# A change to a kernel

A Trainium2 kernel in Tile. Each change is traced through the code before it is run; then its result is given, and at the end why.

## The inputs

From the reference program:

~~~python
D_MODEL = 2048
BATCH = 1
SEQ = 256
DEPTH = 2
N_MIXERS = 2
N_MLA_LAYERS = (DEPTH + 1) // 2
N_SSM_LAYERS = DEPTH // 2
D_FF = 4 * D_MODEL
RMS_EPS = 1e-6
MLA_HEADS = 16
QK_NOPE_DIM = 128
QK_ROPE_DIM = 64
QK_HEAD_DIM = QK_NOPE_DIM + QK_ROPE_DIM
V_HEAD_DIM = 128
Q_LORA_RANK = 512
KV_LORA_RANK = 512
MLA_IN_DIM = Q_LORA_RANK + KV_LORA_RANK + QK_ROPE_DIM
ROPE_THETA = 10000.0
Q_BLOCK = 128
SSM_EXPAND = 2
SSM_D_INNER = SSM_EXPAND * D_MODEL
SSM_HEAD_DIM = 64
SSM_HEADS = SSM_D_INNER // SSM_HEAD_DIM
SSM_GROUPS = 8
SSM_HEADS_PER_GROUP = SSM_HEADS // SSM_GROUPS
SSM_STATE = 128
SSM_CONV_WIDTH = 4
SSM_CHUNK = 256
SSM_CONV_DIM = SSM_D_INNER + 2 * SSM_GROUPS * SSM_STATE
SSM_IN_DIM = SSM_D_INNER + SSM_CONV_DIM + SSM_HEADS
kernel_name = "hybrid_mla_mamba2_sqrelu_trunk"
~~~

The reference program's inputs, by name, type and shape:

~~~text
x: float32 [1, 256, 2048]
positions: int32 [1, 256]
mix_norm_g: float32 [2, 2048]
mlp_norm_g: float32 [2, 2048]
mlp_w_in: float32 [2, 2048, 8192]
mlp_w_out: float32 [2, 8192, 2048]
mla_w_in: float32 [1, 2048, 1088]
mla_q_norm_g: float32 [1, 512]
mla_w_uq: float32 [1, 512, 3072]
mla_kv_norm_g: float32 [1, 512]
mla_w_ukv: float32 [1, 512, 4096]
mla_qk_norm_q: float32 [1, 192]
mla_qk_norm_k: float32 [1, 192]
mla_w_o: float32 [1, 2048, 2048]
ssm_w_in: float32 [1, 2048, 10304]
ssm_conv_w: float32 [1, 4, 6144]
ssm_conv_b: float32 [1, 6144]
ssm_dt_bias: float32 [1, 64]
ssm_a_log: float32 [1, 64]
ssm_d: float32 [1, 64]
ssm_norm_g: float32 [1, 4096]
ssm_w_out: float32 [1, 4096, 2048]
~~~

## The kernel

This version passes the check below. Parts that the changes do not touch are left out, as marked.

~~~python
import math
from contextlib import ExitStack
import numpy as np
import concourse.bacc as bacc
import concourse.bass as bass
import concourse.tile as tile
from concourse import bass_utils, mybir
F32 = mybir.dt.float32
F32R = mybir.dt.float32r
I32 = mybir.dt.int32
AF = mybir.ActivationFunctionType
ALU = mybir.AluOpType
AX = mybir.AxisListType
PSUM = bass.MemoryType.PSUM
P = 128
S = 256
D = 2048
FF = 8192
EPS = 1e-6
HEADS = 16
UNITS = 8
HD = 192
GROUPS = 8
SCALE = HD ** -0.5
NEG = -1.0e30
LEAST = -3.0e38
MAGIC = 12582912.0
C_ID, C_G0, C_GQ, C_GK, C_MQ, C_TRI, C_SEL = 0, 128, 144, 336, 528, 656, 784
C_INV, C_DTB, C_ALOG, C_CW, C_CB, C_DSK, C_END = 848, 880, 944, 1008, 1200, 1248, 1312
def inv_two_pi_parts():
    from fractions import Fraction
    pi = Fraction(3141592653589793238462643383279502884197169399375105820974944592307816406286, 10 ** 75)
    rest, parts = 1 / (2 * pi), []
    for _ in range(5):
        e = math.floor(math.log2(float(rest)))
        step = Fraction(2) ** (e - 11)
        part = (rest / step).__floor__() * step
        parts.append(float(part))
        rest -= part
    return parts
class Unit:
    def __init__(self, key, nk, n, loads, make):
        self.key, self.nk, self.n, self.loads, self.make = key, nk, n, loads, make
class Load:
    def __init__(self, pool, src):
        self.pool, self.src, self.tile = pool, src, None
class Flow:
    def __init__(self, nc, pools, seq, ahead):
        self.nc, self.pools, self.ahead = nc, pools, ahead
        self.units = [u for entry in seq for u in entry(self)]
        self.loaded, self.done, self.at = 0, 0, 0
        self.split = {}
    def fetch(self, ld, cuts=None, beside=None):
        n = ld.src.shape[-1]
        ld.tile = self.pools[ld.pool].tile([P, 1024], F32, tag=ld.pool, name=f"w{ld.pool}{self.loaded}")
        for o, z in cuts or ((0, n),):
            if cuts:
                beside()
            self.nc.sync.dma_start(ld.tile[:, o:z], ld.src[:, o:z])
    def load(self, upto, cuts=None, beside=None):
        while self.loaded < min(upto, len(self.units)):
            for ld in self.units[self.loaded].loads:
                self.fetch(ld, cuts, beside)
            self.loaded += 1
    def halves(self, raw, n, step=None):
        nc = self.nc
        h = self.pools["wh"].tile([P, 1024], F32R, tag="wh", name=f"wh{self.done}")
        lo = self.pools["wl"].tile([P, 1024], F32R, tag="wl", name=f"wl{self.done}")
        for o in range(0, n, step or n):
            v = slice(o, o + (step or n))
            self.last = nc.scalar.activation(h[:, v], raw[:, v], AF.Copy)
            nc.vector.tensor_tensor(lo[:, v], raw[:, v], h[:, v].bitcast(F32), ALU.subtract)
        return h, lo
    def narrow_halves(self, raw):
        nc = self.nc
        out = []
        for q, p in enumerate(("wh", "wl")):
            t = self.pools[p].tile([P, 1024], F32R, tag=p, name=f"{p}{self.done}")
            v = t.rearrange("p (k r n) -> p k r n", r=2, n=64)
            w = raw.rearrange("p (k n) -> p k n", n=64)[:, 8 * q:8 * q + 8]
            nc.scalar.activation(v[:, :, 0], w, AF.Copy)
            nc.vector.tensor_tensor(v[:, :, 1], w, v[:, :, 0].bitcast(F32), ALU.subtract)
            out.append(t)
        return out
    def convert(self, upto):
        while self.done < min(upto, len(self.units)):
            self.load(self.done + 1)
            self.split[self.done] = self.units[self.done].make()
            self.done += 1
    def next(self, key):
        j, u = self.at, self.units[self.at]
        assert u.key == key, (u.key, key)
        self.load(j + 1 + self.ahead[0])
        self.convert(j + 1 + self.ahead[1])
        self.at += 1
        return u, self.split.pop(j)
    def more(self, key):
        return self.at < len(self.units) and self.units[self.at].key == key
    def piece(self, key):
        while True:
            u, (h, lo) = self.next(key)
            n = u.nk * u.n
            end = not self.more(key)
            yield (u.nk, h[:, :n].rearrange("p (k n) -> p k n", k=u.nk),
                   lo[:, :n].rearrange("p (k n) -> p k n", k=u.nk), end)
            if end:
                return
def classical(key, src, nk=4, n=512):
    def units(flow):
        out = []
        if n == 64:
            ld = Load("raw", src)
            return [Unit(key, nk, n, [ld], lambda: flow.narrow_halves(ld.tile))]
        for k in range(0, nk, 2):
            ld = Load("raw", src[:, k * n:(k + 2) * n])
            first = key == ("ain", "c", 0)
            out.append(Unit(key, 2, n, [ld], lambda ld=ld, f=first: flow.halves(ld.tile, 2 * n, 512 if f else None)))
        return out
    return units
def part(key, src):
    def units(flow):
        ld = Load("raw", src)
        return [Unit(key, 2, 512, [ld], lambda: flow.halves(ld.tile, 1024))]
    return units
def seven(layer, p, src):
    state = {}
    def quarter(d, i, j):
        return src[2 * i + d // 2, 2 * p + j][:, (d % 2) * 1024:(d % 2) * 1024 + 1024]
    def unit(flow, name, d):
        nc = flow.nc
        st = state.setdefault(d, {})
        add = lambda out, a, b: nc.vector.tensor_tensor(st[out].tile, st[a].tile, st[b].tile, ALU.add)
        halves = lambda q: flow.halves(st[q].tile, 1024)
        def make():
            if name == "N7":
# ... lines 136 to 139 left out
                return out
            if name == "N5" and d not in LATE5:
                add("b12", "b11", "b12")
                return halves("b12")
            if name == "N6":
# ... lines 145 to 147 left out
                return out
            return halves({"M1": "b11", "N4": "b11", "N5": "b12"}.get(name, name))
        def load(k, pool, q):
            st[k] = Load(pool, quarter(d, *q))
            return st[k]
        loads = {"M1": lambda: [load("b11", "rx", (0, 0))],
                 "N7": lambda: [load("b12", B12, (0, 1)), load("b22", "raw", (1, 1))],
                 "M2": lambda: [load("M2", "raw", (1, 0))], "N3": lambda: [load("N3", "raw", (1, 1))]}
        return Unit(("s", layer, p, name, d), 2, 512, loads.get(name, list)(), make)
    return unit
class Trunk:
    def __init__(self, tc, ctx, d, out):
        self.tc, self.nc, self.d, self.out = tc, tc.nc, d, out
        nc = self.nc
        pool = lambda name, bufs, **kw: ctx.enter_context(tc.tile_pool(name=name, bufs=bufs, **kw))
# ... lines 163 to 168 left out
        self.gb = pool("gb", 2)
        self.wp = {"raw": pool("raw", 6), "wh": pool("wh", 4), "wl": pool("wl", 4)}
        self.queue, self.pump = [], None
        self.nsm = 0
        self.uid = 0
    def name(self, s):
        self.uid += 1
        return f"{s}_{self.uid}"
    def banks(self, ctx, *sizes):
        pools = [ctx.enter_context(self.tc.tile_pool(name=name, bufs=n, space=PSUM, reuse_waits="tile"))
                 for name, n in zip(("acc", "sm", "yp"), sizes)]
        self.acc, self.sm, self.yp = pools + pools[-1:] * (3 - len(pools))
    def ps(self, pool, name):
        return pool.tile([P, 512], F32, tag=pool.name, name=self.name(name))
    def later(self, n, fn):
        self.queue.append([n, fn])
    def tick(self):
        ready = []
        for e in self.queue:
            e[0] -= 1
        ready = [e for e in self.queue if e[0] < 0]
        self.queue = [e for e in self.queue if e[0] >= 0]
        for e in ready:
            e[1]()
        if self.pump:
            self.pump()
    def drain(self):
        while self.queue:
            self.tick()
    def stat(self, n):
        return self.st.tile([P, 16], F32, tag="st", name=self.name("st"))[:, :n]
    def scratch(self):
        return self.s2.tile([P, 512], F32, tag="s2", name=self.name("s2"))
    def acc_tile(self):
        return self.ps(self.acc, "acc")
    def bank(self, wide=True):
        if wide == "acc":
            return self.acc_tile()
        self.nsm += 1
        if wide and self.nsm % 2:
            return self.ps(self.yp, "yp")
        return self.ps(self.sm, "sm")
    def ktile(self, pool, dt=F32R):
        return pool.tile([P, 4, 256], dt, tag=pool.name, name=self.name(pool.name))
    def rsqrt(self, ssq, n, width, eps=EPS, scale=None):
        nc = self.nc
        r = self.stat(n)
        if width:
            ssq, v = self.stat(n), ssq
            nc.gpsimd.tensor_scalar(ssq, v, 1.0 / width, eps, ALU.mult, ALU.add)
        nc.gpsimd.tensor_tensor(r, ssq, self.mhalf[:, :n], ALU.pow)
        return r
    def square_sum(self, src, acc, scale=1.0):
        n = src.shape[-1]
        junk = self.scratch()
        self.nc.scalar.activation(junk[:, :n], src, AF.Square, scale=scale, accum_out=acc)
    def split_out(self, h, lo, src):
        self.nc.scalar.activation(h, src, AF.Copy)
        self.nc.vector.tensor_tensor(lo, src, h.bitcast(F32), ALU.subtract)
    def transposes(self, src, h, lo, t, wide=True):
        sl = slice(t * P, (t + 1) * P)
        self.transposed(src, h[:, :, sl], lo[:, :, sl], wide)
    def transposed(self, src, h, lo, wide=True):
        b = self.bank(wide)
        for j in range(4):
            self.nc.tensor.transpose(b[:, j * P:(j + 1) * P], src[:, j * P:(j + 1) * P], self.ident)
        self.split_out(h, lo, b.rearrange("p (k n) -> p k n", k=4))
    def block(self, keys, lhs, n=512, accs=None, first=True, last=True, mid=()):
        nc = self.nc
        if accs is None:
            accs = [self.acc_tile() for _ in range(2)]
        kt = 0
        for ik, key in enumerate(keys):
            for nk, wh, wl, end in self.flow.piece(key):
                en = last and ik == len(keys) - 1 and end
                for q in range(nk):
                    for t in range(2):
                        ah, al = lhs(kt + q, t)
                        nc.tensor.matmul(accs[t][:, :n], ah, wh[:, q, :], start=first and kt + q == 0, stop=False)
                        nc.tensor.matmul(accs[t][:, :n], al, wh[:, q, :], start=False, stop=False)
                for q in range(nk):
                    for t in range(2):
                        nc.tensor.matmul(accs[t][:, :n], lhs(kt + q, t)[0], wl[:, q, :], start=False, stop=en and q == nk - 1)
                kt += nk
                if not end:
                    for fn in mid:
                        fn()
            self.tick()
        return accs
    def products(self, accs, key, lhs, kt, first, last):
        nc = self.nc
        u, (h, lo) = self.flow.next(key)
        for q in range(2):
            k = 2 * kt + q
            wh, wl = h[:, q * 512:(q + 1) * 512], lo[:, q * 512:(q + 1) * 512]
            for t, b in enumerate(accs):
                ah, al = lhs(k, t)
                nc.tensor.matmul(b, ah, wh, start=first and q == 0, stop=False)
                nc.tensor.matmul(b, ah, wl, start=False, stop=False)
                nc.tensor.matmul(b, al, wh, start=False, stop=last and q == 1)
    def narrow_block(self, key, tiles, then, lag=1):
        nc = self.nc
        w = [t.rearrange("p (k n) -> p k n", n=P) for t in self.flow.next(key)[1]]
        acc = self.bank(False)
        for kt in range(16):
            for i in range(2):
                nc.tensor.matmul(acc[:, :256], w[kt // 8][:, kt % 8], tiles[kt // 4][i][:, kt % 4],
                                 start=kt == 0 and i == 0, stop=kt == 15 and i == 1)
        s = self.scratch()
        nc.vector.tensor_copy(s[:, :256], acc[:, :256])
        def fold():
            b = self.bank(False)
            for t in range(2):
                nc.tensor.matmul(b[:, t * 64:(t + 1) * 64], s[:, t * P:(t + 1) * P], self.cst[:, C_SEL:C_SEL + 64],
                                 start=True, stop=True)
            then(b)
        self.later(lag, fold)
        self.tick()
    def from_tiles(self, tiles, off=0):
        def lhs(kt, t):
            h, lo = tiles[(kt + off) // 4]
            sl = slice(t * P, (t + 1) * P)
            return h[:, (kt + off) % 4, sl], lo[:, (kt + off) % 4, sl]
        return lhs
    def boundary_begin(self, gain, by_tile=False):
        self.nx = {} if by_tile else [None] * 4
        self.by_tile = by_tile
        self.nx_ssq = self.stat(8)
        self.nx_gain = gain
    def gain_tile(self, src):
        t = self.gb.tile([P, 512], F32, tag="gb", name=self.name("gb"))
        self.nc.sync.dma_start(t, src)
        return t
    def finalize(self, nb, accs, wide=True):
        nc = self.nc
        g = self.gain_tile(self.nx_gain[nb])
        if not self.by_tile:
            self.nx[nb] = (self.ktile(self.xtp), self.ktile(self.xtp))
        elif nb % 2 == 0:
            for t in range(2):
                self.nx[nb // 2, t] = [self.ktile(self.xtp).rearrange("p a b -> p (a b)").rearrange("p (k n) -> p k n", n=P)
                                       for _ in range(2)]
        for t in range(2):
            if self.by_tile:
                h, lo = (v[:, 4 * (nb % 2):4 * (nb % 2) + 4] for v in self.nx[nb // 2, t])
            else:
                h, lo = (v[:, :, t * P:(t + 1) * P] for v in self.nx[nb])
            x = self.x[t][nb]
            nc.vector.tensor_tensor(x, accs[t], x, ALU.add)
            xg = self.scratch()
            nc.vector.tensor_tensor(xg, x, g, ALU.mult)
            self.square_sum(x, self.nx_ssq[:, t * 4 + nb:t * 4 + nb + 1])
            self.later(0, lambda h=h, lo=lo, xg=xg: self.transposed(xg, h, lo, wide))
    def boundary_end(self):
        self.xT = self.nx
        self.set_rstd(self.nx_ssq)
    def set_rstd(self, ssq):
        tot = self.stat(2)
        self.nc.vector.tensor_reduce(tot, ssq.rearrange("p (t n) -> p t n", t=2), AX.X, ALU.add)
        r = self.rsqrt(tot, 2, D)
        keep = self.rs_pool[self.phase % 2]
        self.phase += 1
        self.nc.gpsimd.tensor_copy(keep[:, 0:2], r)
        self.nc.gpsimd.tensor_scalar(keep[:, 2:4], r, 0.5, None, ALU.mult)
        self.rs = [keep[:, t:t + 1] for t in range(2)]
        self.rsh = [keep[:, 2 + t:3 + t] for t in range(2)]
    def add_residual(self, nb, accs):
        for t in range(2):
            x = self.x[t][nb]
            self.nc.vector.tensor_tensor(x, accs[t], x, ALU.add)
    def start(self, seq):
        nc, d = self.nc, self.d
        self.flow = Flow(nc, self.wp, seq, (6, 3))
        cst = self.c.tile([P, C_END], F32, name="cst")
        self.cst = cst
        self.ident = cst[:, C_ID:C_ID + P]
        self.mhalf = self.c.tile([P, 16], F32, name="mhalf")
        warm = self.s2.tile([P, 512], F32R, tag="s2", name="warm")
        nc.vector.memset(warm.bitcast(F32), 1.0)
        bank = self.ps(self.sm, "warmed")
        for _ in range(WARM):
            nc.tensor.matmul(bank, warm[:, :P], warm, start=True, stop=True)
        nc.gpsimd.memset(self.mhalf, -0.5)
        nc.scalar.dma_start(cst[:, C_G0:C_GQ], d["cst"][:, C_G0:C_GQ])
        nc.scalar.activation(self.stat(1), self.mhalf[:, :1], AF.Copy)
        raws = [self.ktile(self.k4, F32) for _ in range(4)]
        parts = [(0, slice(k, k + 1)) for k in range(4)] + [(1, slice(0, 2)), (1, slice(2, 4)), (2, slice(0, 4)), (3, slice(0, 4))]
        def some_x():
            j, k = parts.pop(0)
            nc.sync.dma_start(raws[j][:, k], d["xT"][j][:, k])
        self.flow.load(2, ((0, 512), (512, 1024)), some_x)
        for u in range(3, 7):
            some_x()
            self.flow.load(u)
        self.pos = self.c.tile([P, 2], I32, name="pos")
        self.x = [[self.res.tile([P, 512], F32, name=f"x{t}{n}") for n in range(4)] for t in range(2)]
        self.rs_pool = [self.c.tile([P, 4], F32, name=f"rs{i}") for i in range(2)]
        self.phase = 0
        self.xT = [(self.ktile(self.xtp), self.ktile(self.xtp)) for _ in range(4)]
        def split_x(j, ks):
            h, lo = self.xT[j]
            for k in ks:
                g = cst[:, C_G0 + 4 * j + k:C_G0 + 4 * j + k + 1]
                if (j, k) == (0, 0):
                    nc.vector.tensor_scalar(h[:, k], raws[j][:, k], g, None, ALU.mult)
                else:
                    nc.scalar.activation(h[:, k], raws[j][:, k], AF.Copy, scale=g)
                nc.vector.scalar_tensor_tensor(lo[:, k], raws[j][:, k], g, h[:, k].bitcast(F32), ALU.mult, ALU.subtract)
        split_x(0, (0,))
        self.flow.convert(1)
        split_x(0, (1, 2))
        self.flow.convert(2)
        split_x(0, (3,))
        self.flow.load(7)
        nc.sync.dma_start(cst[:, :C_G0], d["cst"][:, :C_G0])
        nc.sync.dma_start(cst[:, C_GQ:], d["cst"][:, C_GQ:])
# ... lines 385 to 389 left out
        def stats(n):
            for t in range(2):
                nc.sync.dma_start(self.x[t][n], d["x"][t * P:(t + 1) * P, n * 512:(n + 1) * 512])
                self.square_sum(self.x[t][n], ssq[:, t * 4 + n:t * 4 + n + 1])
            if n == 3:
                self.set_rstd(ssq)
        for n, at in enumerate(X_AT):
            self.later(at, lambda n=n: stats(n))
    def mlp(self, layer, gain):
        with ExitStack() as ctx:
            self.banks(ctx, 4, 2, 2)
            mp = ctx.enter_context(self.tc.tile_pool(name="mlp", bufs=1, reuse_waits="tile"))
            for name, n in (("rx", 4), ("ry", 1)):
                self.flow.pools[name] = ctx.enter_context(self.tc.tile_pool(name=name, bufs=n, reuse_waits="tile"))
            self.flow.ahead = (4, 3)
            self.mlp_body(mp, layer, gain)
    def combinations(self, mp, xa):
        nc = self.nc
        f, S = {}, {}
        def whole(i, t):
            pool = "rx" if len(f) < 3 else "ry"
            f[i, t] = self.flow.pools[pool].tile([P, 1024], F32, tag=pool, name=self.name("xf"))
            h, lo = (v.rearrange("p k n -> p (k n)").bitcast(F32) for v in xa[i, t])
            nc.vector.tensor_tensor(f[i, t], h, lo, ALU.add)
            return f[i, t]
        def put(name, src, pool):
            S[name] = [(self.ktile(self.xtp).rearrange("p a b -> p (a b)") if pool is None else
                        pool.tile([P, 1024], F32R, name=self.name("s" + name))).rearrange("p (k n) -> p k n", n=P)
                       for _ in range(2)]
            self.split_out(*[v.rearrange("p k n -> p (k n)") for v in S[name]], src)
        def less(out, a, b):
            nc.vector.tensor_tensor(out, a, b, ALU.subtract)
            return out
        def one():
            a21, a11 = whole(0, 1), whole(0, 0)
            a22 = whole(1, 1)
            less(a22, a21, a22)
            put("N5", a22, mp)
            f["s1"] = a22
        def two():
            put("N7", less(f[0, 1], f[0, 1], f[0, 0]), mp)
            put("N6", less(f[0, 0], f[0, 0], f["s1"]), mp)
            a12 = whole(1, 0)
            less(a12, a12, f[0, 0])
        def three():
            put("N3", f[1, 0], None)
        return S, (one, two, three)
    def mlp_body(self, mp, layer, gain):
# ... lines 438 to 440 left out
        def hidden(r, pp, j, t):
            nc.scalar.activation(r, r, AF.Square)
            if (pp, j) not in us:
                us[pp, j] = (self.ktile(self.k4), self.ktile(self.k4))
            h, lo = us[pp, j]
            return lambda wide: self.transposes(r, h, lo, t, wide)
        def relu(src, t):
            r = self.scratch()
            nc.scalar.activation(r, src, AF.Relu, scale=rs[t])
            return r
        def lhs_x(kt, t):
            return [v[:, kt % 8] for v in xa[kt // 8, t]]
        def lhs_u(pp):
            return self.from_tiles([us[pp, 0], us[pp, 1]])
        S, steps = self.combinations(mp, xa)
        S["M1"], S["N4"], S["M2"] = xa[0, 0], xa[1, 1], xa[1, 0]
        out, bank, v, count = {}, {}, {}, {}
        due = []
        at = [0.0, 0.0]
        def when(us, fn):
            due.append((at[0] + us, fn))
        def move(us):
            at[0] += us
            for e in [e for e in due if e[0] <= at[0]]:
                due.remove(e)
                e[1]()
        def turn(r, p, j, t, us):
            fn = hidden(r, p, j, t)
            at[1] = max(at[0] + us, at[1] + TR_GAP)
            due.append((at[1], lambda: fn(False)))
        def pair_of_banks(pool):
            return [pool.tile([P, 512], F32, tag=pool.name, name=self.name(pool.name)) for _ in range(2)]
        sub = lambda o, a, b: nc.vector.tensor_tensor(o, a, b, ALU.subtract)
        plus = lambda o, a, b: nc.vector.tensor_tensor(o, a, b, ALU.add)
        def relu_in_place(r, t):
            nc.scalar.activation(r, r, AF.Relu, scale=rs[t])
            return r
# ... lines 478 to 505 left out
        for tok in tokens:
            key = (tok[0], layer) + tok[1:]
            if tok[0] == "s":
# ... lines 509 to 512 left out
                if count.setdefault(name, 0) % 4 == 0:
                    pool = self.sm if name == "N7" else self.acc
                    bank[name] = pool.tile([P, 512], F32, tag=pool.name, name=self.name("st"))
# ... lines 516 to 559 left out
    def result(self, t, nb, cols, acc):
        x = self.x[t][nb][:, cols]
        self.nc.vector.tensor_tensor(x, acc[:, cols], x, ALU.add)
        self.nc.sync.dma_start(self.out[t * P:(t + 1) * P, nb * 512 + cols.start:nb * 512 + cols.stop], x)
    def last_block(self, keys, lhs):
        units = [(wh, wl) for key in keys for nk, wh, wl, end in self.flow.piece(key)]
        for t, cols in ((0, slice(0, 512)), (1, slice(0, 256)), (1, slice(256, 512))):
            acc = self.acc_tile()
            for i, (wh, wl) in enumerate(units):
                for q in range(2):
                    ah, al = lhs(2 * i + q, t)
                    for a, w in ((ah, wh), (al, wh), (ah, wl)):
                        self.nc.tensor.matmul(acc[:, cols], a, w[:, q, cols], start=i + q == 0 and w is wh and a is ah,
                                              stop=i == len(units) - 1 and q == 1 and w is wl)
            self.result(t, 3, cols, acc)
    def rope_tables(self, mp):
        nc = self.nc
        self.cc = mp.tile([P, 4, 64], F32, name="cc")
        self.ss = mp.tile([P, 4, 64], F32, name="ss")
        posf = self.stat(2)
        nc.vector.tensor_copy(posf, self.pos)
        ang = mp.tile([P, 2, 2, 32], F32, name="ang")
        inv = self.cst[:, C_INV:C_INV + 32]
        raw = mp.tile([P, 2, 32], F32, name="angr")
        for t in range(2):
            nc.vector.tensor_scalar(raw[:, t], inv, posf[:, t:t + 1], None, ALU.mult)
        hi = mp.tile([P, 2, 32], F32R, name="angh")
# ... lines 587 to 590 left out
        tot = mp.tile([P, 128], F32, name="angs")
        pr = mp.tile([P, 128], F32, name="angp")
        rd = mp.tile([P, 128], F32, name="angq")
        def fraction(v, c=MAGIC):
            nc.vector.tensor_scalar(rd, v, c, c, ALU.add, ALU.subtract)
            nc.vector.tensor_tensor(v, v, rd, ALU.subtract)
# ... lines 597 to 631 left out
    def rope(self, mp, x):
        nc = self.nc
        m = x.shape[2]
        cc, ss = (v.rearrange("p (t h) f -> p t h f", t=2)[:, :, 0:m] for v in (self.cc, self.ss))
        a = mp.tile([P, 4, 64], F32, tag="ropea", name=self.name("ra"), bufs=1).rearrange("p (t h) f -> p t h f", t=2)[:, :, 0:m]
        b = mp.tile([P, 4, 64], F32, tag="ropeb", name=self.name("rb"), bufs=1).rearrange("p (t h) f -> p t h f", t=2)[:, :, 0:m]
        nc.gpsimd.tensor_tensor(a, x, cc, ALU.mult)
        nc.gpsimd.tensor_tensor(b[:, :, :, 0:32], x[:, :, :, 32:64], ss[:, :, :, 0:32], ALU.mult)
        nc.gpsimd.tensor_tensor(b[:, :, :, 32:64], x[:, :, :, 0:32], ss[:, :, :, 32:64], ALU.mult)
        nc.gpsimd.tensor_tensor(x, a, b, ALU.add)
# ... lines 642 to 656 left out
    def mla(self, gain):
        nc, d = self.nc, self.d
        with ExitStack() as ctx:
            mp = ctx.enter_context(self.tc.tile_pool(name="mla", bufs=1, reuse_waits="tile"))
            self.mla_body(mp, gain)
    def mla_body(self, mp, gain):
        nc, d = self.nc, self.d
        cq = [mp.tile([P, 4, 256], F32R, name=f"cq{i}") for i in range(2)]
        ckv = [mp.tile([P, 4, 256], F32R, name=f"ckv{i}") for i in range(2)]
        mask = mp.tile([P, 384], F32, name="mask")
        def setup():
            nc.gpsimd.memset(mask[:, P:256], 0.0)
            for o in (0, 256):
                nc.scalar.activation(mask[:, o:o + P], self.cst[:, C_MQ:C_MQ + P], AF.Copy)
            self.rope_tables(mp)
        self.later(2, setup)
        xT = self.from_tiles(self.xT)
        accs = self.block([("ain", "c", q) for q in range(4)], xT)
        for fn in self.latent(accs, d["kvg"], ckv):
            self.later(3, fn)
        accs = self.block([("ain", "q", q) for q in range(4)], xT)
        lat = self.latent(accs, d["qg"], cq)
        kro = mp.tile([P, 2, 64], F32, name="kro")
        krss = mp.tile([P, 4], F32, name="krss")
        kraw = mp.tile([P, 2, 64], F32, name="kraw")
        def k_rope(b):
            for t in range(2):
                nc.vector.tensor_scalar(kraw[:, t], b[:, t * 64:(t + 1) * 64], self.rs[t], None, ALU.mult)
                for h in range(2):
                    self.square_sum(kraw[:, t], krss[:, 2 * t + h:2 * t + h + 1], scale=HD ** -0.5)
                nc.vector.tensor_tensor(kro[:, t], kraw[:, t], self.cst[:, C_GK + 128:C_GK + 192], ALU.mult)
            nc.vector.tensor_scalar(krss, krss, EPS, None, ALU.add)
# ... lines 689 to 693 left out
        U = [dict() for _ in range(UNITS)]
        def s0q(u):
            U[u]["q"] = self.block([("uq", u)], cqT, n=384)
        def q_stats(u):
            accs = U[u]["q"]
            ssq = self.stat(4)
            for t in range(2):
                for h in range(2):
                    self.square_sum(accs[t][:, h * HD:(h + 1) * HD], ssq[:, 2 * t + h:2 * t + h + 1])
            U[u]["qr"] = self.rsqrt(ssq, 4, HD)
        def q_norm(u):
            accs, r = U[u]["q"], U[u]["qr"]
            qn = mp.tile([P, 2, 2 * HD], F32, tag="qn", name=f"qn{u}", bufs=2)
            for turned in (True, False):
                for t in range(2):
                    for h in range(2):
                        o, i, n = (256 + h * 64, P, 64) if turned else (h * P, 0, P)
                        nc.vector.scalar_tensor_tensor(qn[:, t, o:o + n], accs[t][:, h * HD + i:h * HD + i + n],
                                                       r[:, 2 * t + h:2 * t + h + 1], gq[:, i:i + n], ALU.mult, ALU.mult)
                if turned:
                    self.rope(mp, qn[:, :, 256:384].rearrange("p t (h f) -> p t h f", h=2))
            U[u]["qn"] = qn
        def s0kv(u, mid=()):
            accs = self.block([("ukv", u)], ckvT, mid=mid)
            v = mp.tile([P, 2, 2, P], F32, tag="v", name=f"v{u}", bufs=3)
            ssq, tot = self.stat(4), self.stat(4)
            for t in range(2):
                for h in range(2):
                    self.square_sum(accs[t][:, h * P:(h + 1) * P], ssq[:, 2 * t + h:2 * t + h + 1], scale=HD ** -0.5)
            nc.gpsimd.tensor_tensor(tot, ssq, krss, ALU.add)
            for t in range(2):
                nc.scalar.activation(v[:, t].rearrange("p h f -> p (h f)"), accs[t][:, 256:512], AF.Copy)
            U[u]["kv"], U[u]["kr"], U[u]["v"] = accs, self.rsqrt(tot, 4, 0), v
        def k_norm(u):
            accs, r = U[u]["kv"], U[u]["kr"]
            kn = mp.tile([P, 2, 2 * HD], F32, tag="kn", name=f"kn{u}", bufs=2)
            for t in range(2):
                for h in range(2):
                    rc = r[:, 2 * t + h:2 * t + h + 1]
                    nc.vector.scalar_tensor_tensor(kn[:, t, h * P:(h + 1) * P], accs[t][:, h * P:(h + 1) * P], rc, gk[:, 0:P],
                                                   ALU.mult, ALU.mult)
                    nc.scalar.activation(kn[:, t, 256 + h * 64:320 + h * 64], kro[:, t], AF.Copy, scale=rc)
            U[u]["kn"] = kn
# ... lines 737 to 787 left out
        def s3(u):
            p = U[u]["p"]
            pT = self.ktile(self.xtp, F32).rearrange("p a b -> p (a b)")
            for h in range(2):
                b = self.bank()
                for i in range(3):
                    nc.tensor.transpose(b[:, i * P:(i + 1) * P], p[:, h * 384 + i * P:h * 384 + (i + 1) * P], self.ident)
                if h == 0:
                    nc.vector.tensor_copy(pT[:, 0:384], b[:, 0:384])
                else:
                    nc.scalar.activation(pT[:, 384:768], b[:, 0:384], AF.Copy)
            U[u]["pT"] = pT
        def s4(u):
            pT, v = U[u]["pT"], U[u]["v"]
            b = self.bank()
            for h in range(2):
                o = h * 256
                nc.tensor.matmul(b[:, o:o + 256], v[:, 0, h], pT[:, h * 384:h * 384 + 256], start=True, stop=False)
                nc.tensor.matmul(b[:, o + P:o + 256], v[:, 1, h], pT[:, h * 384 + 256:h * 384 + 384], start=False, stop=True)
            h, lo = oT[u // 2]
            k = (u % 2) * 2
            self.split_out(h[:, k:k + 2], lo[:, k:k + 2], b.rearrange("p (k n) -> p k n", k=2))
            U[u].clear()
        lhs = self.from_tiles(oT)
        wo = lambda nb, qs: [("wo", q, nb) for q in qs]
        def wob(nb, q, accs=None):
            return self.block(wo(nb, [q]), self.from_tiles(oT, 4 * q), accs=accs, first=q == 0, last=q == 3)
# ... lines 815 to 861 left out
    def ssm(self, gain):
        with ExitStack() as ctx:
            self.banks(ctx, 4, 4)
            sp = ctx.enter_context(self.tc.tile_pool(name="ssm", bufs=1, reuse_waits="tile"))
            dp = ctx.enter_context(self.tc.tile_pool(name="cum", bufs=1, space=bass.MemoryType.DRAM))
            self.ssm_body(sp, dp, gain)
    def ssm_body(self, sp, dp, gain):
        nc, d, cst = self.nc, self.d, self.cst
        lhs_x = self.from_tiles(self.xT)
        xT, rs = self.xT, self.rs
        dt = sp.tile([P, 2, 64], F32, name="dt")
        cumT = sp.tile([P, 2, 64], F32, name="cumT")
        edge = sp.tile([P, 2, 64], F32, name="edge")
        cumD = dp.tile([32, 2 * S], F32, name="cumD")
        cb, fm, xg, xd, yT, ws = {}, {}, {}, {}, {}, {}
        waiting, ready, gated = [], set(), set()
        at, due = [0.0, 0.0], []
        count = [0]
        def when(us, fn):
            count[0] += 1
            due.append((at[0] + us, count[0], fn))
        def small(us, fn, gap=2.6):
            at[1] = max(at[0] + us, at[1] + gap)
            when(at[1] - at[0], fn)
        def move(us):
            at[0] += us
            while due and min(due)[0] <= at[0]:
                e = min(due)
                due.remove(e)
                e[2]()
# ... lines 892 to 894 left out
        def evac(accs):
            ev = []
            for t in range(2):
                e = self.scratch()
                nc.scalar.activation(e, accs[t], AF.Copy, scale=rs[t])
                ev.append(e)
            return ev
        def conv(ev, ct, dst, after, lag=5):
# ... lines 903 to 923 left out
        def bc_done(name, i, accs):
            t = self.ktile(self.k4, F32)
            fm[name, i] = t
            def after():
                if ("B", i) in fm and ("C", i) in fm and name == "C":
                    for g in range(4 * i, 4 * i + 4):
                        small(7, lambda g=g: cb_group(g))
            conv(evac(accs), (32 if name == "B" else 40) + 4 * i,
                 lambda j, a: t[:, 2 * j:2 * j + 2].rearrange("p a b -> p (a b)"), after, 8)
        def cb_group(g):
            B, C = fm["B", g // 4][:, g % 4], fm["C", g // 4][:, g % 4]
            b = self.ps(self.sm, "sm")
            nc.tensor.matmul(b[:, 0:256], B[:, 0:P], C, start=True, stop=True)
            nc.tensor.matmul(b[:, 256:384], B[:, P:256], C[:, P:256], start=True, stop=True)
            at[0] += 0.65
            t = sp.tile([P, 3, P], F32, name=f"cb{g}")
            for i in range(2):
                nc.vector.tensor_tensor(t[:, i], b[:, 2 * i * P:2 * i * P + P], diagonal(), ALU.mult)
            nc.scalar.activation(t[:, 2], b[:, P:256], AF.Copy)
            cb[g] = t
        def dt_products():
            w = [t.rearrange("p (k n) -> p k n", n=P) for t in self.flow.next(("si", "dt", 0, 0))[1]]
            acc = self.ps(self.sm, "sm")
            for kt in range(16):
                for i in range(2):
                    nc.tensor.matmul(acc[:, :256], w[kt // 8][:, kt % 8], xT[kt // 4][i][:, kt % 4],
                                     start=kt == 0 and i == 0, stop=kt == 15 and i == 1)
            v = self.scratch()
            nc.vector.tensor_copy(v[:, :256], acc[:, :256])
            def fold():
                b = self.ps(self.sm, "sm")
                for t in range(2):
                    nc.tensor.matmul(b[:, t * 64:(t + 1) * 64], v[:, t * P:(t + 1) * P], cst[:, C_SEL:C_SEL + 64],
                                     start=True, stop=True)
                dt_chain(b)
            small(4, fold)
        def dt_chain(b):
            work = self.scratch()
            v, e, z, q = (work[:, i * P:(i + 1) * P].rearrange("p (t h) -> p t h", t=2) for i in range(4))
            for t in range(2):
                nc.vector.scalar_tensor_tensor(v[:, t], b[:, t * 64:(t + 1) * 64], rs[t], cst[:, C_DTB:C_DTB + 64],
                                               ALU.mult, ALU.add)
            more = self.scratch()
            s, la = (more[:, i * P:(i + 1) * P].rearrange("p (t h) -> p t h", t=2) for i in range(2))
            aneg = more[:, 256:320]
# ... lines 969 to 981 left out
            for t in range(2):
                nc.vector.scalar_tensor_tensor(la[:, t], dt[:, t], -1.0, aneg, ALU.mult, ALU.mult)
            ones = self.scratch()
            nc.gpsimd.memset(ones[:, 0:P], 1.0)
            keep = self.scratch()
            cum = keep[:64, 0:256]
            def cums():
                b = self.ps(self.sm, "sm")
                nc.tensor.matmul(b[:64, 0:P], la[:, 0], diagonal(), start=True, stop=True)
                nc.tensor.matmul(b[:64, P:256], la[:, 0], ones[:, 0:P], start=True, stop=False)
                nc.tensor.matmul(b[:64, P:256], la[:, 1], diagonal(), start=False, stop=True)
                at[0] += 0.7
                nc.scalar.activation(cum, b[:64, 0:256], AF.Copy)
                nc.scalar.dma_start(cumD.rearrange("a (b s) -> (a b) s", b=2), cum)
                small(2, back)
            def back():
                b = self.ps(self.sm, "sm")
                for t in range(2):
                    nc.tensor.transpose(b[:, t * 64:(t + 1) * 64], cum[:, t * P:(t + 1) * P], self.ident[:64, :64])
                nc.tensor.matmul(b[:, 128:192], ones[:, 0:P], la[:, 0], start=True, stop=True)
                at[0] += 0.4
                nc.vector.tensor_copy(cumT.rearrange("p t h -> p (t h)"), b[:, 0:128])
                for t in range(2):
                    nc.vector.tensor_tensor(edge[:, t], b[:, 128:192], cumT[:, t], ALU.subtract)
                nc.scalar.activation(edge[:, 0], edge[:, 0], AF.Exp)
                nc.scalar.activation(edge[:, 1], edge[:, 1], AF.Exp, scale=-1.0)
                nc.vector.tensor_tensor(edge[:, 0], edge[:, 0], dt[:, 0], ALU.mult)
            small(15, cums)
        def x_done(g, accs):
# ... lines 1011 to 1013 left out
            def dst(j, a):
                fmx[j] = a
                return a
            def back(t):
# ... lines 1018 to 1022 left out
                x = sp.tile([P, 512], F32, tag="xtm", name=f"xtm{g}_{t}", bufs=XTM)
                nc.scalar.activation(x, b, AF.Copy)
                w = sp.tile([P, 512], F32, tag="xd", name=f"xd{g}_{t}", bufs=XD)
                nc.vector.tensor_tensor(heads_of(w), heads_of(x), spread(dt[:, t], g), ALU.mult)
                xg[g][t], xd[g][t] = x, w
                if t == 0:
                    xw = self.scratch()
                    nc.gpsimd.tensor_tensor(heads_of(xw), heads_of(x), spread(edge[:, 0], g), ALU.mult)
                    small(6, lambda: across(xw))
# ... lines 1032 to 1036 left out
            def across(xw):
                b = self.ps(self.sm, "sm")
                nc.tensor.matmul(b, cb[g][:, 2], xw, start=True, stop=True)
                at[0] += 0.9
                far = self.scratch()
                nc.vector.tensor_tensor(heads_of(far), heads_of(b), spread(edge[:, 1], g), ALU.mult)
                nc.gpsimd.tensor_tensor(xg[g][1], xg[g][1], far, ALU.add)
            def after():
                small(10, lambda: back(0))
                small(10, lambda: back(1))
            conv(ev, 4 * g, dst, after)
        def heads(g):
            cm = []
            for i in range(4):
                m = sp.tile([P, 2, 2, P], F32, tag="cm", name=f"cm{g}_{i}", bufs=4)
                nc.sync.dma_start(m.rearrange("p a t n -> p (a t n)"), cumD[4 * g + i:4 * g + i + 1].to_broadcast([P, 2 * S]))
                cm.append(m)
            def exponent(i):
                for k in range(2):
                    for t in range(2):
                        h = 8 * g + 2 * i + k
                        nc.scalar.activation(cm[i][:, k, t], cm[i][:, k, t], AF.Relu, bias=cumT[:, t, h:h + 1], scale=-1.0)
            def decay():
                for m in cm:
                    nc.scalar.activation(m, m, AF.Exp, scale=-1.0)
                scores = cb[g][:, 0:2].rearrange("p t n -> p (t n)").unsqueeze(1).to_broadcast([P, 2, 2 * P])
                for m in cm:
                    v = m.rearrange("p a t n -> p a (t n)")
                    nc.vector.tensor_tensor(v, v, scores, ALU.mult)
                small(10, product)
            def product():
                y = [self.ps(self.yp, "y") for t in range(2)]
                for t in range(2):
                    for i in range(8):
                        o = slice(i * 64, (i + 1) * 64)
                        for r in (slice(0, 64), slice(64, 128)):
                            nc.tensor.matmul(y[t][r, o], cm[i // 2][:, i % 2, t, r], xd[g][t][:, o], start=True, stop=True)
                at[0] += 1.8
# ... lines 1075 to 1080 left out
                def done():
                    ready.add(g)
                    gate(g)
# ... lines 1084 to 1087 left out
        def z_done(g, accs):
            ws[g] = []
            for t in range(2):
                w = self.scratch()
                nc.scalar.activation(w, accs[t], AF.Silu, scale=rs[t])
                ws[g].append(w)
            gate(g)
        def gate(g):
            if g not in ready or g not in ws:
                return
            ng = self.gain_tile(d["sng"][g])
            ssq = self.stat(2)
            for t in range(2):
                x = xg[g][t]
                nc.gpsimd.tensor_tensor(x, ws[g][t], x, ALU.mult)
                self.square_sum(x, ssq[:, t:t + 1])
            r = self.rsqrt(ssq, 2, 512)
            yT[g] = (self.ktile(self.k4), self.ktile(self.k4))
            for t in range(2):
                nc.vector.scalar_tensor_tensor(ws[g][t], xg[g][t], r[:, t:t + 1], ng, ALU.mult, ALU.mult)
            def turn(t):
                sl = slice(t * P, (t + 1) * P)
                b = self.ps(self.sm, "sm")
                for j in range(4):
                    nc.tensor.transpose(b[:, j * P:(j + 1) * P], ws[g][t][:, j * P:(j + 1) * P], self.ident)
                at[0] += 0.45
                self.split_out(yT[g][0][:, :, sl], yT[g][1][:, :, sl], b.rearrange("p (k n) -> p k n", k=4))
            small(10, lambda: turn(0))
            small(10, lambda: turn(1))
            small(12, lambda: gated.add(g))
        done = {"B": lambda i, a: bc_done("B", i, a), "C": lambda i, a: bc_done("C", i, a), "x": x_done, "z": z_done}
        accs = None
        for tok in ssm_plan():
            kind = tok[0]
            if kind == "dt":
                dt_products()
                move(3.9)
            elif kind == "o":
                _, i, nb, o = tok
                if o == 0:
                    assert 2 * i in gated and 2 * i + 1 in gated, (tok, at[0], gated)
                    out = [self.acc_tile() for _ in range(2)]
                self.products(out, ("so", i, nb, o), self.from_tiles(yT_of(yT, i)), o, o == 0, o == 3)
                if o == 3:
                    self.add_residual(nb, out)
                move(2.72)
            else:
                _, name, i, o = tok
                if o == 0:
                    accs = [self.acc_tile() for _ in range(2)]
                self.products(accs, ("si", name, i, o), lhs_x, o, o == 0, o == 7)
                if o % 2:
                    self.tick()
                if o == 7:
                    done[name](i, accs)
                move(2.72)
        while due:
            assert at[0] < 1e6
            move(max(0.0, min(due)[0] - at[0]))
        assert len(gated) == GROUPS
        self.boundary_begin(gain, True)
        for pair in ((0, 1), (2, 3)):
            accs = {}
            for nb in pair:
                accs[nb] = self.block([("so", 6, nb)], self.from_tiles(yT_of(yT, 3)), last=False)
            for nb in pair:
                self.block([("so", 7, nb)], self.from_tiles([yT[7]]), accs=accs[nb], first=False)
                self.finalize(nb, accs[nb], False)
        self.boundary_end()
def yT_of(yT, i):
    return [yT[2 * i], yT[2 * i + 1]]
XTM, XD = 6, 4
def ssm_plan():
    out = []
    for step in SSM_ORDER:
        if step == "dt0":
            out.append(("dt",))
            continue
        kind, i = step[0], int(step[1])
        if kind == "o":
            for nb in range(4) if len(step) == 2 else [int(c) for c in step[2:]]:
                out += [("o", i, nb, o) for o in range(4)]
        else:
            out += [("u", kind, i, o) for o in range(8)]
    return out
X_AT = (1, 2, 3, 3)
SSM_ORDER = ["B0", "dt0", "C0", "x0", "x1", "B1", "C1", "z0", "z1", "x2", "x3", "o0", "z2", "z3", "x4", "x5", "o1",
             "z4", "z5", "x6", "x7", "o201", "z6", "z7", "o223"]
B12 = "raw"
WARM = 7
LATE5 = ()
TR = (10, 8, 7, 7, 5)
TR_GAP = 4
PAUSE = 2.7
def merged(p, blocks):
    main = [(n, d) for d in range(4) for n in ("M1", "N7", "N5", "N6") if n != "N5" or d not in LATE5]
# ... lines 1184 to 1191 left out
    def ready(n, d):
        if n in ("N4", "N5"):
            return t >= done.get(("N6", d), 1e9) + 12 or (n, d) in main
        if n == "M2":
            return t >= done.get(("M1", 3), 1e9) + 7
        if n == "N3":
            return t >= max(done.get((q, 3), 1e9) for q in ("N5", "N6")) + 7
        return True
    while main or late or second or units:
        op = next((q for q in (late, main, second) if q and ready(*q[0])), None)
        filler = t >= rest and len(units) > (4 if p == 7 and op else 0)
        if filler and (op is None or work > t * ve / pe - 2):
            b, o = units.pop(0)
            out.append(b + (o,))
# ... lines 1206 to 1208 left out
        else:
# ... lines 1210 to 1212 left out
            out.append(("s", p, n, d))
            t, work = t + 1.36, work + (1.22 if n == "N5" and d in LATE5 else vector.get(n, 2.44))
            done[n, d] = t
            if n in ("N5", "N6") and d == 3 and {("N5", 3), ("N6", 3)} <= set(done):
                work += 2.73
            elif d == 3 and n in ("N4", "M2", "N3"):
                work += 0.68
    return out
def plan():
    out = [("c", 0, 0, o) for o in range(8)]
    for p in range(1, 8):
        first = [(("o", p - 2, 3), 4)] if p > 1 else [(("c", 0, 1), 8)]
        out += merged(p, first + [(("o", p - 1, nb), 4) for nb in range(4 if p == 7 else 3)])
    return out
def sequence(d):
    seq = []
    add = lambda *a: seq.append(classical(*a))
# ... lines 1230 to 1245 left out
    def mlp(i):
        mi, mo = d[f"mi{i}"], d[f"mo{i}"]
        unit = [seven(i, p, mi) for p in range(8)]
        for tok in plan():
            if tok[0] == "s":
                seq.append(lambda flow, t=tok: [unit[t[1]](flow, *t[2:])])
            else:
                kind, p, j, o = tok
# ... lines 1254 to 1261 left out
    for tok in ssm_plan():
        if tok[0] == "dt":
            add(("si", "dt", 0, 0), d["sidt"], 16, 64)
        else:
            kind, name, i, o = tok
            src = d["so"][2 * name + o // 2, i] if kind == "o" else d["si"][o // 2, col(name, i)]
            seq.append(part((("so",) if kind == "o" else ("si",)) + (name, i, o), src[:, (o % 2) * 1024:(o % 2) * 1024 + 1024]))
    for pair in ((0, 1), (2, 3)):
        for k in (6, 7):
# ... lines 1271 to 1274 left out
def trunk(tc, d, out):
    with ExitStack() as ctx:
        ctx.enter_context(tc.manual_schedule(engines={mybir.EngineType.PE}))
        k = Trunk(tc, ctx, d, out)
        with ExitStack() as front:
            k.banks(front, 8)
            k.start(sequence(d))
            k.mla(d["g"][0])
        k.mlp(0, d["g"][1])
        k.ssm(d["g"][2])
        k.mlp(1, None)
        k.drain()
def pieces(w, n=512):
    K, N = w.shape
    return np.ascontiguousarray(w.reshape(K // 512, 4, P, N // n, n).transpose(0, 3, 2, 1, 4)).reshape(K // 512, N // n, P, 4 * n)
def narrow(w):
    return np.ascontiguousarray(w.reshape(16, P, 64).transpose(1, 0, 2)).reshape(P, 1024)
def rows(v, n):
    return np.ascontiguousarray(np.broadcast_to(v.reshape(-1, 1, n), (v.size // n, P, n)))
def kernel(x, positions, mix_norm_g, mlp_norm_g, mlp_w_in, mlp_w_out,
# ... lines 1295 to 1311 left out
    for i in range(2):
        a[f"mi{i}"] = pieces(f(mlp_w_in)[i])
        a[f"mo{i}"] = pieces(f(mlp_w_out)[i])
    a["si"] = pieces(wi[:, :10240])
    a["sidt"] = narrow(wi[:, 10240:])
    a["so"] = pieces(f(ssm_w_out)[0])
    a["g"] = np.stack([rows(f(mlp_norm_g)[0], 512), rows(f(mix_norm_g)[1], 512), rows(f(mlp_norm_g)[1], 512)])
    a["qg"] = rows(f(mla_q_norm_g)[0], 512)[0]
    a["kvg"] = rows(f(mla_kv_norm_g)[0], 512)[0]
    a["sng"] = rows(f(ssm_norm_g)[0], 512)
    one = np.ones((P, P), np.float32)
    upper = np.triu(one, 1)
# ... lines 1324 to 1333 left out
    d = {k: nc.dram_tensor(k, v.shape, I32 if k == "pos" else F32, kind="ExternalInput").ap() for k, v in a.items()}
    out = nc.dram_tensor("out", (S, D), F32, kind="ExternalOutput").ap()
# ... lines 1336 to 1340 left out
~~~

## The check

Each version is built for the chip and then run in the instruction-level simulator with its race detector on. The run must end, and the outputs must be finite and agree with the reference within bounds. A version can fail by a data race, a semaphore race, a deadlock, NaN or inf, wrong values, a read of memory that it has not written, or a refusal by the build. The simulator fills memory that was never written with NaN and refuses most reads of bytes that still belong to an earlier tile. Tile gives a tile its slot at its first write; tiles of one tag take their slots in the order in which the code first writes them, while other ready work may be reordered; a deadlock over slots is found when the kernel is built. The race detector takes semaphore waits and drains, with what follows from them, as order. Queue order serves between TensorE's matmuls and transposes, except in the row-tile case below; on another engine it does not order a compute instruction's write after an earlier compute instruction's read, whatever the distance. It also counts as data races, when nothing orders them, two engines on one PSUM bank and 32-partition quadrant, reads included; two matmuls from different row tiles of one tiling mode into one bank and quadrant; and two Pool instructions in which different Q7 cores both read or both write the same 16 partitions, the cores being counted from each operand's start partition. A wait on an engine's compute instruction covers its earlier compute instructions. Most reads of SBUF or PSUM bytes last written under another tensor's name are refused, padding included.

## Change 1, to the kernel above

~~~diff
--- before.py
+++ after.py
@@ -266,6 +266,31 @@
                 nc.tensor.matmul(b, ah, wh, start=first and q == 0, stop=False)
                 nc.tensor.matmul(b, ah, wl, start=False, stop=False)
                 nc.tensor.matmul(b, al, wh, start=False, stop=last and q == 1)
+    def products_rows(self, accs, key, lhs, kt, first, last):
+        nc = self.nc
+        u, (h, lo) = self.flow.next(key)
+        for q in range(2):
+            k = 2 * kt + q
+            wh, wl = h[:, q * 512:(q + 1) * 512], lo[:, q * 512:(q + 1) * 512]
+            ops = [lhs(k, t) for t in range(2)]
+            pairs = [[(a, wh), (a, wl), (al, wh)] for a, al in ops]
+            for i in range(3):
+                for n, (t, r) in enumerate(((0, 0), (1, 1), (0, 1), (1, 0))):
+                    a, w = pairs[t][i]
+                    sl = slice(64 * r, 64 * r + 64)
+                    nc.tensor.matmul(accs[t], a[sl], w[sl], start=first and q == 0 and i == 0 and n < 2,
+                                     stop=last and q == 1 and i == 2 and n >= 2)
+    def products_cols(self, accs, key, lhs, kt, first, last):
+        nc = self.nc
+        u, (h, lo) = self.flow.next(key)
+        for q in range(2):
+            k = 2 * kt + q
+            wh, wl = h[:, q * 512:(q + 1) * 512], lo[:, q * 512:(q + 1) * 512]
+            for t, b in enumerate(accs):
+                ah, al = lhs(k, t)
+                for i, (a, w) in enumerate(((ah, wh), (ah, wl), (al, wh))):
+                    for r in (slice(0, 64), slice(64, 128)):
+                        nc.tensor.matmul(b[r], a[:, r], w, start=first and q == 0 and i == 0, stop=last and q == 1 and i == 2)
     def narrow_block(self, key, tiles, then, lag=1):
         nc = self.nc
         w = [t.rearrange("p (k n) -> p k n", n=P) for t in self.flow.next(key)[1]]
@@ -1135,7 +1160,8 @@
                 _, name, i, o = tok
                 if o == 0:
                     accs = [self.acc_tile() for _ in range(2)]
-                self.products(accs, ("si", name, i, o), lhs_x, o, o == 0, o == 7)
+                run = {("z", 1): self.products_rows}.get((name, i), self.products)
+                run(accs, ("si", name, i, o), lhs_x, o, o == 0, o == 7)
                 if o % 2:
                     self.tick()
                 if o == 7:
~~~

### Trace

1. The diff, hunk by hunk.
- Hunk 1a adds `products_rows`. It takes one weight unit from `self.flow.next(key)` (tags `wh`, `wl`, F32R, [128, 1024]). Each K=128 matmul becomes two K=64 matmuls on `a[sl]`, `w[sl]`, with `sl` = partitions 0:64 or 64:128. Both write the whole `accs[t]` ([128, 512] F32, pool `acc`, one PSUM bank each).
- Hunk 1b adds `products_cols`, which slices the output partitions `b[r]` and the stationary columns `a[:, r]`.
- Hunk 2 routes the tokens with `(name, i) == ("z", 1)` to `products_rows`, for `o` = 0..7. All other tokens of this branch stay on `self.products`. No pool, tag, `bufs` or shape changes.

2. Is `products_cols` ever called? The dictionary is `{("z", 1): self.products_rows}` with the default `self.products`. The method has no call in the printed code and emits no instruction.

3. Is the new path reached? `SSM_ORDER` holds `"z1"`. In `ssm_plan`, `kind, i = step[0], int(step[1])` gives `("u", "z", 1, o)` for `o` in 0..7. The loop unpacks `_, name, i, o = tok`, so the key `("z", 1)` matches eight times. At `o == 0` the line `accs = [self.acc_tile() for _ in range(2)]` makes two tiles. Call their banks A (`accs[0]`) and B (`accs[1]`). They live until `z_done` reads them with `AF.Silu`.

4. Does the flow stay in step? `products_rows` calls `self.flow.next(key)` once per call, as `products` does, with the same key `("si", name, i, o)`. The assert `u.key == key` holds, and the load and conversion order is unchanged, so the slot order of `raw`, `wh` and `wl` does not move.

5. Operands.
- `lhs_x = self.from_tiles(self.xT)` returns `h[:, k % 4, sl]` and `lo[:, k % 4, sl]`, each [128, 128] F32R, for `k = 2 * kt + q`.
- At `o` = 0, `k` = 0, 1. At `o` = 4, `k` = 8, 9. At `o` = 7, `k` = 14, 15, which is tile 3, indices 2 and 3, inside the four tiles.
- `a[sl]` is [64, 128] and `w[sl]` is [64, 512]. Both start at partition `64 * r`, in SBUF.
- The Trainium skill, TensorE: Matmul & The Clock Gate, states that the row of the tile position comes from the partition where the two operands start, at 0, 32, 64 or 96, and the column from where the output starts. So `r = 0` is row tile 0 and `r = 1` is row tile 64, both at column 0. Both positions are legal.
- All bytes read were written under the same tile names by `halves` and `transposed` before the change too.
- Whether float32r has a further limit under row tiling, the Trainium skill does not say. A refusal is therefore not shown by the printed lines and remains a side risk.

6. The matmul order, by hand, for `o = 0, q = 0`. `pairs[t]` is `[(ah, wh), (ah, wl), (al, wh)]`, since `for a, al in ops` binds `a` to the high half.
- i=0, n=0: bank A, rows 0:64, `start=True`
- i=0, n=1: bank B, rows 64:128, `start=True`
- i=0, n=2: bank A, rows 64:128, `start=False`
- i=0, n=3: bank B, rows 0:64, `start=False`
- i=1, n=0: bank A, rows 0:64
- i=1, n=1: bank B, rows 64:128
- i=1, n=2: bank A, rows 64:128
- i=1, n=3: bank B, rows 0:64

The same four-step pattern repeats for i=2, for q=1 and for every `o`. That is 12 matmuls per `q`, 24 per call and 192 for the block.

7. Are the flags and sums right if the matmuls run one after another?
- `start` is true only for `first and q == 0 and i == 0 and n < 2`. That is once for A (n=0) and once for B (n=1), each the first write to its bank, each covering 128 partitions and 512 columns.
- Every later matmul finds the written-bits set and adds.
- `stop` is true at `o = 7, q = 1, i = 2`, for n=2 (last write to A) and n=3 (last write to B).
- Each bank gets both halves of the contraction for all three products and all 16 `k`: 16 × 3 × 2 = 96 matmuls per bank, 192 in total, which agrees with step 6.

The arithmetic equals that of `products` up to summation order.

8. Do two row tiles write one bank and quadrant with nothing but the queue between them?
- The output `accs[t]` is unsliced, so each matmul writes all four quadrants of its bank.
- Bank A is written by row tile 0 at n=0 and by row tile 64 at n=2. Bank B is written by row tile 64 at n=1 and by row tile 0 at n=3. All four are 64-row, 128-column tiles, so the tiling mode is the same.
- The Trainium skill, PSUM — Partial Sum Buffer, states that different row tiles may not access one bank at the same time and that software must synchronise them. It also states that two such writes into one bank and quadrant were measured to raise the collision error.
- The check accepts queue order between TensorE instructions except across row tiles, and it lists this pair as a data race.

9. Does anything order n=0 before n=2?
- The only instruction between them on TensorE is n=1, on bank B and row tile 64. It is neither a drain nor a wait on n=0.
- The semaphore waits these matmuls carry are for their inputs and slot: ScalarE's `activation(h...)`, VectorE's `tensor_tensor(lo...)`, and the release of the `acc` slot by its earlier reader. At i=0, n=0 and n=2 read `wh` and `ah`, whose producers do not depend on n=0.
- Tile gives two TensorE instructions on one tile queue order only. `tc.manual_schedule(engines={PE})` fixes issue order, which is again queue order.
- The interleave keeps adjacent matmuls n=0/n=1 and n=2/n=3 on different banks, and n=1/n=2 share a row tile. It puts one instruction of distance between the conflicting pair, and distance is not order under the check.

The pair (n=0, n=2) on bank A is unordered, as is (n=1, n=3) on bank B. The pair (i=0, n=2) and (i=1, n=0) follows in the opposite direction.

10. Neighbours on TensorE. Before the block stand full-array matmuls of `z0` or transposes released by `move`, in another tiling mode and on other tiles. Slot reuse of `acc` is released through the reader of the earlier tile. After the block, `z_done` waits on the last matmul into each bank, and a wait covers that engine's earlier instructions, so the ScalarE reads of A and B are ordered.

11. Space and slots. No tile is added, and `move(2.72)` and `self.tick()` are called as before, so the traced order of all other work and the slot dependencies stay the same. The bodies of `conv`, `x_done`, `back` and `product` are partly left out, and the change does not touch them.

12. Weighing. The flags, indices and sums are right, and no slot cycle or unwritten read is introduced. The fault of steps 8 and 9 does not depend on timing: it is present at the third matmul of `z1`, `o = 0`, where row tile 64 writes bank A after row tile 0 with queue order alone. A refusal of float32r operands at K=64 would come earlier, but no printed line shows one. The forecast is a data race reported on the PSUM bank of `accs[0]`.

Verdict before the run: it fails with a data race (chance of passing: 6 in 100).

### Result

The version failed with a data race.

~~~text
PsumBankConflict: PSUM bank conflict (core 0): PE WRITE(acc_775_10356) and the earlier PE WRITE(acc_775_10356) both use PSUM bank 2, partitions 0-31, and nothing orders them: the earlier instruction is PE instruction #5212 and engine PE is only synchronized with PE instructions through #5167. PSUM collision: two Tensor Engine matmuls from different row tiles (stationary operands at SBUF partitions 0 and 64, tiling mode 64x128) write the same PSUM bank quadrant (partitions 0-127 and 0-127) without ordering. The PE array runs different row tiles of one tiling mode concurrently; on trn2 this is NRT error 1004 (PSUM_COLLISION) at 4 or more fp32 columns per matmul and silently wrong sums at 1-2 columns.
Prior Instruction I-10364 :  PE Matmult out=[dt.float32@acc_775_10356_set:[[512, 128], [1, 512]]] in=[dt.float32r@wh478_10255_set:[[1024, 64], [1, 512]], dt.float32r@xt_636_8409_set:[[1024, 64], [1, 128]]] start_tensor_calc=True stop_tensor_calc=False tile_size=(64, 128) tile_position=(0, 0) 
Current Instruction I-10366 :  PE Matmult out=[dt.float32@acc_775_10356_set:[[512, 128], [1, 512]]] in=[dt.float32r@wh478_10255_set+65536:[[1024, 64], [1, 512]], dt.float32r@xt_636_8409_set+65536:[[1024, 64], [1, 128]]] start_tensor_calc=False stop_tensor_calc=False tile_size=(64, 128) tile_position=(64, 0) 
~~~

## Trying a fix

Steps 8 and 9 found it: I-10364 (row tile 0) and I-10366 (row tile 64) both write `acc_775_10356`, bank 2, and PE is synchronized only through #5167, before #5212. Each row tile needs its own accumulator per `t`, summed in `z_done`; that keeps row tiling without waits.

~~~diff
--- before.py
+++ after.py
@@ -276,9 +276,9 @@
             pairs = [[(a, wh), (a, wl), (al, wh)] for a, al in ops]
             for i in range(3):
-                for n, (t, r) in enumerate(((0, 0), (1, 1), (0, 1), (1, 0))):
+                for t, r in ((0, 0), (1, 1), (0, 1), (1, 0)):
                     a, w = pairs[t][i]
                     sl = slice(64 * r, 64 * r + 64)
-                    nc.tensor.matmul(accs[t], a[sl], w[sl], start=first and q == 0 and i == 0 and n < 2,
-                                     stop=last and q == 1 and i == 2 and n >= 2)
+                    nc.tensor.matmul(accs[2 * r + t], a[sl], w[sl], start=first and q == 0 and i == 0,
+                                     stop=last and q == 1 and i == 2)
     def products_cols(self, accs, key, lhs, kt, first, last):
         nc = self.nc
@@ -1115,5 +1115,10 @@
             for t in range(2):
                 w = self.scratch()
-                nc.scalar.activation(w, accs[t], AF.Silu, scale=rs[t])
+                src = accs[t]
+                if len(accs) > 2:
+                    nc.scalar.activation(w, src, AF.Copy)
+                    nc.vector.tensor_tensor(w, accs[2 + t], w, ALU.add)
+                    src = w
+                nc.scalar.activation(w, src, AF.Silu, scale=rs[t])
                 ws[g].append(w)
             gate(g)
@@ -1160,5 +1165,5 @@
                 _, name, i, o = tok
                 if o == 0:
-                    accs = [self.acc_tile() for _ in range(2)]
+                    accs = [self.acc_tile() for _ in range(4 if (name, i) == ("z", 1) else 2)]
                 run = {("z", 1): self.products_rows}.get((name, i), self.products)
                 run(accs, ("si", name, i, o), lhs_x, o, o == 0, o == 7)
~~~

Each of four banks now receives one row tile: 48 matmuls, one start, one stop. The vector add has one PSUM input. `z1` fills all four `acc` slots, so it must wait for the reads of `z0`; those reads need scratch slots whose count is in left-out lines. If later PE work alone frees them, the build deadlocks. That is unlikely, because the readers are traced at once and no scratch is added. Chance of passing: 84 in 100.

The patched version passed the check.

The patch cures the fault: each row tile has its own banks, and row tiling of `z1` stays. The pass confirms the values and clears the feared slot deadlock, a doubt that rested on left-out lines; nothing ran on a chip. It takes all four `acc` slots where two served before, so `z1` can issue at most its first two matmuls, into the two slots that `z0` does not hold, before the reads of `z0` free the others. The uncalled `products_cols` stays unproven; the printed code shows no other place to mend.

## Why change 1 failed

The rule that decides the case is in the message and in the Trainium skill, PSUM — Partial Sum Buffer: different row tiles may not use one bank at once, and software must synchronise them. The unchanged `products` also accumulates into `accs`, but with whole 128-partition operands, for which queue order suffices.

A chip may be harmed too, if the two writes overlap in time (not run): that page measured error 1004 from 4 fp32 columns per matmul, and these write 512.

The trace in hindsight. The forecast was right. Steps 8 and 9 decided it, and they hold. Step 10's list of neighbours is too short: `move` also releases the matmuls of `cb_group` before the block. The first result settles the doubt of steps 5 and 12: the build accepted float32r operands at `tile_size=(64, 128)`. The further pairs of step 9 are the same fault, and the patched version does not have them. Step 5 took the writers and shape of `self.xT` partly from left-out lines, and step 10's slot release rested on builder behaviour that is not printed; neither carried the verdict. Step 7's sums went untested in the failing version, since its run failed on the conflict; the patched version sums the halves in another order and agrees with the reference.

To carry over. When a change splits a matmul's contraction into partition slices, list for each PSUM tile the start partitions of the operands that write it. Two different starts in one tiling mode into one bank and quadrant need separate PSUM tiles, a real wait or an explicit drain; interleaving them with matmuls to another bank is not order.
